# A change to a kernel

A Trainium2 kernel in raw Bass. Each change is traced through the code before it is run; then its result is given, and at the end why.

## The inputs

From the reference program:

~~~python
D_MODEL = 2048
BATCH = 1
SEQ = 256
DEPTH = 1
DEC_BATCH = 1
DEC_SEQ = 64
PAST_LEN = 128
CHUNK = 64
N_PAST_CHUNKS = 8
A_REACH = N_PAST_CHUNKS * CHUNK
HEAD_DIM = 128
H_A = 8
H_B = 8
W_A = H_A * HEAD_DIM
W_B = H_B * HEAD_DIM
REL_CLIP = 128
N_REL = 2 * REL_CLIP + 1
D_FF = 4 * D_MODEL
D_PLE = 256
Q_BLOCK = 128
RMS_EPS = 1e-6
D_IN = 3 * W_A + 3 * W_B + H_B + 2 * D_MODEL
SPLITS = [int(s) for s in np.cumsum([W_A, W_A, W_A, W_B, W_B, W_B, H_B, D_MODEL])]
SCALE = HEAD_DIM ** -0.5
NEG = -1e30
kernel_name = 'hybrid_chunkband_fox_stream_step'
_drawn_inputs = setup_inputs
def setup_inputs(seed: int = 0) -> dict:
    key = jax.random.key(seed)
    ks = jax.random.split(key, 32)
    f32 = jnp.float32
    la = min(A_REACH, PAST_LEN)
    def nrm(k, shape, scale=1.0):
        return jax.random.normal(k, shape, f32) * scale
    def gain(k, shape):
        return 1.0 + 0.05 * jax.random.normal(k, shape, f32)
    return {
        'x_prompt': nrm(ks[0], (BATCH, SEQ, D_MODEL)),
        'x_sample': nrm(ks[1], (DEC_BATCH, DEC_SEQ, D_MODEL)),
        'p_prompt': nrm(ks[2], (DEPTH, BATCH, SEQ, D_PLE)),
        'p_sample': nrm(ks[3], (DEPTH, DEC_BATCH, DEC_SEQ, D_PLE)),
        'cache_a_k': nrm(ks[4], (DEPTH, DEC_BATCH, la, H_A, HEAD_DIM)),
        'cache_a_v': nrm(ks[5], (DEPTH, DEC_BATCH, la, H_A, HEAD_DIM)),
        'cache_b_k': nrm(ks[6], (DEPTH, DEC_BATCH, PAST_LEN, H_B, HEAD_DIM)),
        'cache_b_v': nrm(ks[7], (DEPTH, DEC_BATCH, PAST_LEN, H_B, HEAD_DIM)),
        'cache_b_logf': jax.nn.log_sigmoid(3.0 + nrm(ks[8], (DEPTH, DEC_BATCH, PAST_LEN, H_B))),
        'g_mix': gain(ks[9], (DEPTH, D_MODEL)),
        'w_in': nrm(ks[10], (DEPTH, D_MODEL, D_IN), D_MODEL ** -0.5),
        'b_f': 3.0 + 0.5 * jax.random.normal(ks[11], (DEPTH, H_B), f32),
        'rel_bias': nrm(ks[12], (DEPTH, H_A, N_REL), 0.1),
        'w_a_proj': nrm(ks[13], (DEPTH, W_A, D_MODEL), W_A ** -0.5),
        'w_b_proj': nrm(ks[14], (DEPTH, W_B, D_MODEL), W_B ** -0.5),
        'w_o': nrm(ks[15], (DEPTH, D_MODEL, D_MODEL), D_MODEL ** -0.5),
        'g_mlp': gain(ks[16], (DEPTH, D_MODEL)),
        'w_up': nrm(ks[17], (DEPTH, D_MODEL, D_FF), D_MODEL ** -0.5),
        'w_down': nrm(ks[18], (DEPTH, D_FF, D_MODEL), D_FF ** -0.5),
        'g_ple': gain(ks[19], (DEPTH, D_MODEL)),
        'w_ple_gate': nrm(ks[20], (DEPTH, D_MODEL, D_MODEL), D_MODEL ** -0.5),
        'w_ple_proj': nrm(ks[21], (DEPTH, D_PLE, D_MODEL), D_PLE ** -0.5),
        'g_final': gain(ks[22], (D_MODEL,)),
    }
def setup_inputs(seed=0):
    import zlib
    import numpy as np
    out = dict(_drawn_inputs(seed))
    spreads = {}
    factors = {'cache_b_logf': 20.643, 'rel_bias': 7.67, 'g_ple': 22.38}
    for name, (base, spread) in spreads.items():
        noise = np.random.default_rng([zlib.crc32(name.encode()), seed]).standard_normal(out[name].shape)
        drawn = base * np.exp(spread * noise) if base else spread * noise
        out[name] = __import__('jax').numpy.asarray(drawn.astype(out[name].dtype))
    for name, factor in factors.items():
        out[name] = (out[name] * factor).astype(out[name].dtype)
    return out
~~~

## The kernel

This version passes the check below. Parts that the changes do not touch are left out, as marked.

~~~python
import numpy as np
import concourse.bass as bass
from concourse import mybir
F32 = mybir.dt.float32
F32R = mybir.dt.float32r
ALU = mybir.AluOpType
ACT = mybir.ActivationFunctionType
AX_X = mybir.AxisListType.X
P = 128
D_MODEL = 2048
HEADS = 8
HD = 128
PAST = 128
NEW = 64
SEQ = 256
TOK = NEW + SEQ
KEYS = PAST + TOK
KB = D_MODEL // P
D_FF = 4 * D_MODEL
QUARTERS = D_FF // D_MODEL
D_PLE = 256
CHUNK = 64
SLAB_KB = 8
SLAB = SLAB_KB * P
SLOTS = 4
EPS = 1e-6
SCALE = HD ** -0.5
NEG = -1e30
REL_CLIP = 128
BIAS_ROW = 384
S0, S1 = 0, PAST + NEW
P0, P1, P2 = S1, S1 + P, S1 + P + SEQ
UNITS = 2 * HEADS
T_UNIT = 0
T_MERGE = T_UNIT + 3 * UNITS
T_OUT = T_MERGE + 3 * KB
T_FF = T_OUT + KB
T_PLE = T_FF + QUARTERS * 2 * KB
T_GATE = T_PLE + 2
T_END = T_GATE + KB
MIX, MLP, PLE, FINAL = range(4)
HEAD = 3
HEAD_SLABS = [2 * t for t in range(HEAD)] + [2 * t + 1 for t in range(HEAD)]
HEAD_BANKS = (2, 3, 0)
X_CHUNKS = ((0, 2), (2, 2), (4, 4), (8, 4), (12, 4))
WF_STEP = 24
WF_LOW = 32
WF_COLS = WF_STEP * (KB - 1) + P
Y_ROWS = ((0, 0, P), (P, 0, P), (TOK - P, P - (TOK - 2 * P), TOK - 2 * P))
Y_BLOCKS = 4
Y_PIECES = tuple((rows, group) for group in range(KB // Y_BLOCKS) for rows in range(len(Y_ROWS)))
Y_BANKS = (0, 1, 2, 3, 7, 4 + T_GATE % 2, 4 + (T_GATE + KB - 1) % 2)
class Panel:
    def __init__(self, first, stride=0, turn=0):
        self.first, self.stride, self.turn = first, stride, turn
        self.half = first % 2
    def plus(self, n):
        return Panel(self.first + n, self.stride, self.turn)
    def count(self, per=1, add=0):
        fixed = per * self.first + add
        return fixed + self.turn * (per * self.stride) if self.stride else fixed
    def loads(self):
        fixed = 16 * (self.first // 2 + 1)
        return fixed + self.turn * (8 * self.stride) if self.stride else fixed
class Unit:
    def __init__(self, head, mixer):
        self.head, self.mixer = head, mixer
    def count(self, per=1, add=0):
        return self.head * (2 * per) + (per * self.mixer + add)
def hybrid_layer(nc, io):
    from contextlib import ExitStack
    with ExitStack() as ctx:
        def sb(name, shape, dt=F32):
            return ctx.enter_context(nc.sbuf_tensor(name, shape, dt))
        def sem(name):
            return ctx.enter_context(nc.semaphore(name))
        def under(name, shape, dt=F32):
            guard = nc.sbuf_tensor(name, shape, dt)
            t = guard.__enter__()
            guard.__exit__(None, None, None)
            return t
# ... lines 82 to 100 left out
        ssq = sb("ssq", [P, TOK])
        sq = sb("sq", [P, TOK])
        eps = sb("eps", [P, 1])
        neg_max = sb("neg_max", [P, 3])
# ... lines 105 to 116 left out
        f_keys = sb("f_keys", [P, KEYS])
        probs = sb("probs", [P, P2])
        probs_t = sb("probs_t", [P, 512])
        logf = sb("logf", [HEADS, KEYS])
        f_sum = f_keys
        banks = ctx.enter_context(nc.psum_tensor("banks", [P, 8, 512], F32))
        SCORES, SAMPLE, VALUES, TURNED = 4, 5, 6, 7
        SUMS = VALUES
        GATE_BANK = 4
        FORGET = SAMPLE
        o_acc = banks[:, SAMPLE, S1:S1 + TOK]
        bias_rows = nc.dram_tensor("bias_rows", [HEADS, P, 2 * P], F32).ap()
        f_rows = nc.dram_tensor("f_rows", [HEADS, KEYS], F32).ap()
        def blk(t, n, count=1):
            return t[:, bass.ds(n * TOK, count * TOK)]
        def tm(n, count=1):
            return tmp[:, n * TOK:(n + count) * TOK]
        def squares(c):
            return ple_part[:, c * 4 * TOK:(c + 1) * 4 * TOK]
        def gain(which, n):
            return gains[:, bass.ds(n + which * KB, 1)]
        def f32(ap):
            return ap.bitcast(F32)
        def wf_part(low):
            first = WF_LOW * low
            pieces = wf[:, first:first + WF_STEP * (KB - 1) + HEADS]
            return bass.AP(tensor=pieces.tensor, offset=pieces.offset, ap=[pieces.ap[0], [WF_STEP, KB], [1, HEADS]])
# ... lines 144 to 146 left out
        s_wlo = sem("slab_lo_ready")
        s_mul = sem("slab_multiplied")
        s_acc = sem("acc_read")
# ... lines 150 to 184 left out
        s_fact = sem("forget_step_scalar")
        s_fst = sem("forget_sums_stored")
        s_brow = sem("bias_rows_stored")
        s_ld = [sem(f"unit_inputs_loaded{m}") for m in range(2)]
# ... lines 189 to 213 left out
        def acc_count(t, add=1):
            return t.count(1, add - (2 if t.first >= T_GATE else 0))
        def token_half(t, half):
            return t[:, half * (TOK // 2):(half + 1) * (TOK // 2)]
        def y_piece(n, at_bank):
            rows, group = Y_PIECES[n]
            first, at, count = Y_ROWS[rows]
            cols = slice(group * Y_BLOCKS * P, (group + 1) * Y_BLOCKS * P)
            if at_bank:
                return banks[at:at + count, Y_BANKS[n % len(Y_BANKS)], 0:Y_BLOCKS * P]
            return y_rows[at:at + count, rows * D_MODEL + cols.start:rows * D_MODEL + cols.stop]
        def by_engine(n, e):
            return (n + 1 - e) // 2
        def after(eng, s, value):
            if not isinstance(value, int) or value > 0:
                eng.wait_ge(s, value)
        def stand(eng, s, value):
            eng.wait_ge(s, value)
            eng.sem_inc(s_pass, 1)
# ... lines 233 to 235 left out
            def load_x(c):
                first, blocks = X_CHUNKS[c]
                cols = slice(first * TOK, (first + blocks) * TOK)
                sp.dma_start(h[:, cols], io["x_t"][:, cols]).then_inc(s_x[c], 16)
            def load_slab(s, slot):
                sp.dma_start(w_raw[:, slot, :], s).then_inc(s_slab[slot], 16)
# ... lines 242 to 268 left out
        def _(pe):
# ... lines 270 to 291 left out
            def token_sums(n, value):
                pe.wait_ge(s_ssq, value)
                nc.tensor.matmul(banks[:, SUMS, 0:TOK], ones[:, :], ssq[:, :], start=True, stop=True).then_inc(s_sum, 1)
            def scores(u):
                m = u.mixer
                q, k, v = q_t[m], k_t[m], v_t[m]
                pe.wait_ge(s_acc, u.count(3, T_UNIT + 3))
                pe.wait_ge(s_ld[m], u.head * 80 + 80)
                after(pe, s_logit, u.count(2))
                after(pe, s_olo, u.count())
                after(pe, s_vcopy, u.count())
                nc.tensor.matmul(banks[:, SCORES, 0:P], q[:, NEW:NEW + P], k[:, S1:S1 + P], start=True, stop=True)
                nc.tensor.matmul(banks[:, SCORES, P:P + SEQ], q[:, NEW + P:TOK], k[:, S1:KEYS], start=True, stop=True)
                nc.tensor.matmul(banks[:, SAMPLE, S0:S1], q[:, 0:P], k[:, 0:S1], start=True, stop=True)
                for j in range(3):
                    tr = nc.tensor.transpose(banks[:, VALUES, j * HD:(j + 1) * HD], v[:, j * P:(j + 1) * P], ident[:, :])
                tr.then_inc(s_score, 1)
            def turn(u):
                pe.wait_ge(s_prob, u.count(3, 3))
                after(pe, s_tcopy, u.count())
                b = banks[:, TURNED, :]
                nc.tensor.transpose(b[:, 0:P], probs[:, 0:P], ident[:, :])
                nc.tensor.transpose(b[:, NEW:NEW + P], probs[:, NEW:NEW + P], ident[:, :])
                nc.tensor.transpose(b[:, P:2 * P], probs[:, P0:P1], ident[:, :])
                nc.tensor.transpose(b[:, 2 * P:3 * P], probs[:, P1:P1 + P], ident[:, :])
                nc.tensor.transpose(b[:, 3 * P:4 * P], probs[:, P1 + P:P2], ident[:, :]).then_inc(s_turn, 1)
            def attend(u):
                pe.wait_ge(s_tcopy, u.count(1, 1))
                pe.wait_ge(s_vcopy, u.count(1, 1))
                pe.wait_ge(s_logit, u.count(2, 2))
                vc = v_cache[u.mixer]
                new, first, second = (v_rows[:, j * HD:(j + 1) * HD] for j in range(3))
                nc.tensor.matmul(o_acc[:, 0:NEW], vc[:, :], probs_t[:, 0:NEW], start=True, stop=False)
                nc.tensor.matmul(o_acc[:, 0:NEW], new, probs_t[:, NEW:P], start=False, stop=True)
                nc.tensor.matmul(o_acc[:, NEW:NEW + P], first, probs_t[:, P:2 * P], start=True, stop=True)
                nc.tensor.matmul(o_acc[:, NEW + P:TOK], first, probs_t[:, 2 * P:3 * P], start=True, stop=False)
                nc.tensor.matmul(o_acc[:, NEW + P:TOK], second, probs_t[:, 3 * P:4 * P], start=False, stop=True).then_inc(s_pv, 1)
            def mix_in(t, between=None, bank_read=False):
                multiply(t, x_hi, x_lo, between=between, bank_read=bank_read)
            def unit(t, before):
                mix_in(t)
                if before:
                    scores(before)
                mix_in(t.plus(1))
                mix_in(t.plus(2), between=(lambda: turn(before)) if before else None)
                if before:
                    attend(before)
            def merge(t, first=False):
                multiply(t, o_hi, o_lo, s_olo if first else None, UNITS, second=2 + t.half)
            def head_step(t, k, slot):
                out = banks[:, HEAD_BANKS[t], 0:TOK]
                ws, xs = slice(k % SLAB_KB * P, (k % SLAB_KB + 1) * P), slice(k * TOK, (k + 1) * TOK)
                nc.tensor.matmul(out, w_hi[:, slot, ws], x_hi[:, xs], start=k == 0, stop=False)
                nc.tensor.matmul(out, w_hi[:, slot, ws], x_lo[:, xs], start=False, stop=False)
                return nc.tensor.matmul(out, w_lo[:, slot, ws], x_hi[:, xs], start=False, stop=k == KB - 1)
            def forget_step(k):
                out, ws, xs = banks[:, FORGET, 0:TOK], slice(k * WF_STEP, k * WF_STEP + P), slice(k * TOK, (k + 1) * TOK)
                nc.tensor.matmul(out, wf[:, ws], x_hi[:, xs], start=k == 0, stop=False)
                nc.tensor.matmul(out, wf[:, ws], x_lo[:, xs], start=False, stop=k == KB - 1)
            pe.wait_ge(s_wf_lo, 1)
            for half in range(2):
                for t in range(HEAD):
# ... lines 354 to 364 left out
                    if s == HEAD + 1:
                        pe.wait_ge(s_const, 3)
                        token_sums(0, 1)
            unit(Panel(T_UNIT + 3), Unit(0, 0))
            with pe.Fori(1, HEADS) as i:
                t = Panel(T_UNIT, 6, i)
                unit(t, Unit(i - 1, 1))
                unit(t.plus(3), Unit(i, 0))
            last = Unit(HEADS - 1, 1)
            mix_in(Panel(T_MERGE), between=lambda: scores(last))
            mix_in(Panel(T_MERGE + 1), between=lambda: turn(last))
# ... lines 376 to 389 left out
            def up(t, first=False):
                multiply(t, x_hi, x_lo, s_xlo if first else None, 2 * KB)
            def down(t, quarter):
                multiply(t, o_hi, o_lo, None if t.half == (T_FF + 1) % 2 else s_olo, quarter * KB + 2 * KB)
# ... lines 394 to 425 left out
            def gate(t, between=None):
                multiply(t, x_hi, x_lo, between=between, base=GATE_BANK)
# ... lines 428 to 433 left out
            def turn_piece(n):
                rows, group = Y_PIECES[n]
                first = Y_ROWS[rows][0]
                for j in range(Y_BLOCKS):
                    block = group * Y_BLOCKS + j
                    src = h[:, block * TOK + first:block * TOK + first + P]
                    tr = nc.tensor.transpose(banks[:, Y_BANKS[n % len(Y_BANKS)], j * P:(j + 1) * P], src, ident[:, :])
                tr.then_inc(s_turned_y, 1)
# ... lines 442 to 448 left out
            for rows, (first, at, count) in enumerate(Y_ROWS):
                out = banks[:, SUMS, rows:rows + 1]
                nc.tensor.matmul(out, ssq[:, first:first + P], ones[:, 0:1], start=True, stop=False)
                mm = nc.tensor.matmul(out, sq[:, first:first + P], ones[:, 0:1], start=False, stop=True)
            mm.then_inc(s_sum, 1)
            for n in range(ready_pieces, len(Y_PIECES)):
# ... lines 455 to 463 left out
        def _(act):
            def split_weights(t, halves=(0, 1)):
                for half in halves:
                    slot = 2 * t.half + half
                    act.wait_ge(s_slab[slot], t.loads())
                    after(act, s_mul, t.count(2, half - SLOTS + 1))
                    nc.scalar.activation(w_hi[:, slot, :], w_raw[:, slot, :], ACT.Copy).then_inc(s_whi, 1)
            def split_slab(s):
                act.wait_ge(s_slab[s % SLOTS], 16 * (s // SLOTS + 1))
                after(act, s_mul, s - SLOTS + 1)
                nc.scalar.activation(w_hi[:, s % SLOTS, :], w_raw[:, s % SLOTS, :], ACT.Copy).then_inc(s_whi, 1)
            def root(n):
                act.wait_ge(s_sum, n)
                nc.scalar.activation(mean[:, :], banks[:, SUMS, 0:TOK], ACT.Sqrt, bias=eps[:, :], scale=1.0 / D_MODEL).then_inc(s_root, 1)
            def ready_root():
                nc.scalar.activation(unused[:, :], ones[:, 0:1], ACT.Sqrt)
            def load_unit(u):
                m, i = u.mixer, u.head
                after(act, s_score, u.count(1, -1))
                after(act, s_logit, u.count(2, -2))
                after(act, s_pv, u.count(1, -1))
                def head(t):
                    return t[bass.ds(i, 1)].rearrange("a p n -> (a p) n")
                if m == 0:
                    rows = head(bias_rows)
                    act.dma_start(bias[0][:, 0:S1], rows[:, 0:S1]).then_inc(s_ld[0], 16)
                    act.dma_start(bias[0][:, P0:P1], rows[:, P:2 * P]).then_inc(s_ld[0], 16)
                    act.dma_start(bias[0][:, P1:P2], rows[:, :]).then_inc(s_ld[0], 16)
                else:
                    after(act, s_bias[1], i * 3)
                    act.dma_start(f_keys[:, :], f_rows[bass.ds(i, 1), :].broadcast_to([P, KEYS])).then_inc(s_ld[1], 16)
                    act.dma_start(f_query[:, 1:3], bass.AP(tensor=f_rows.tensor, offset=i * KEYS + S1,
                                                           ap=[[1, P], [P, 2]]),
                                  allow_slow_non_contiguous=True).then_inc(s_ld[1], 16)
                    act.dma_start(f_query[0:NEW, 0:1], bass.AP(tensor=f_rows.tensor, offset=i * KEYS + PAST,
                                                               ap=[[1, NEW], [1, 1]]),
                                  allow_slow_non_contiguous=True).then_inc(s_ld[1], 16)
                act.dma_start(k_t[m][:, 0:PAST], head(io["k_cache_t"][m])).then_inc(s_ld[m], 16)
                act.dma_start(v_cache[m][:, :], head(io["v_cache"][m])).then_inc(s_ld[m], 16)
            def store_kv(u):
                m, i = u.mixer, u.head
                act.wait_ge(s_acc, u.count(3, T_UNIT + 3))
                for j, src in ((0, k_t[m][:, PAST:KEYS]), (1, v_t[m][:, NEW:NEW + TOK])):
                    out = io["kv_t"][2 * m + j][bass.ds(i, 1)].rearrange("a p n -> (a p) n")
                    act.dma_start(out, src).then_inc(s_kv[m], 16)
            def exps(u):
                act.wait_ge(s_score, u.count(1, 1))
                after(act, s_pv, u.count())
                nc.scalar.activation(v_rows[:, :], banks[:, VALUES, 0:3 * HD], ACT.Copy).then_inc(s_vcopy, 1)
                after(act, s_inv, u.count())
                for n, (rows, c, a, b) in enumerate(((P, 1, P0, P1), (P, 2, P1, P2), (NEW, 0, S0, S1))):
                    act.wait_ge(s_max, u.count(3, n + 1))
                    nc.scalar.activation(probs[0:rows, a:b], probs[0:rows, a:b], ACT.Exp, bias=neg_max[0:rows, c:c + 1],
                                         accum_out=exp_sum[0:rows, c:c + 1]).then_inc(s_exp, 1)
            def copy_turned(u):
                act.wait_ge(s_turn, u.count(1, 1))
                after(act, s_pv, u.count())
                nc.scalar.activation(probs_t[:, :], banks[:, TURNED, :], ACT.Copy).then_inc(s_tcopy, 1)
            def split_output(u):
                stand(act, s_pv, u.count(1, 1))
                nc.scalar.activation(blk(o_hi, u.head + HEADS * u.mixer), o_acc, ACT.Copy).then_inc(s_ohi, 1)
            act.dma_start(wf_raw[:, :], io["w_forget"]).then_inc(s_wf, 16)
            quarter_cols = SLAB // 2
            act.dma_start(w_raw[:, 0, 0:quarter_cols], io["w_slabs"][0][:, 0:quarter_cols]).then_inc(s_first, 16)
            act.dma_start(w_raw[:, 0, quarter_cols:SLAB], io["w_slabs"][0][:, quarter_cols:SLAB]).then_inc(s_slab[0], 16)
            act.dma_start(b_f[:, :], io["b_f"]).then_inc(s_forget, 16)
            act.dma_start(logf[:, 0:PAST], io["logf_cache_t"]).then_inc(s_forget, 16)
            act.wait_ge(s_const, 3)
            ready_root()
            act.wait_ge(s_wf, 16)
            act.wait_ge(s_zero, 2)
            nc.scalar.activation(wf_part(0), wf_blocks, ACT.Copy).then_inc(s_wf_hi, 1)
            act.wait_ge(s_small, 16)
            for c, (first, blocks) in enumerate(X_CHUNKS):
                act.wait_ge(s_x[c], 16)
                for n in range(first, first + blocks):
                    nc.scalar.activation(blk(x_hi, n), blk(h, n), ACT.Copy, scale=gain(MIX, n)).then_inc(s_xhi, 1)
                if c == 0:
                    act.wait_ge(s_first, 16)
                    nc.scalar.activation(w_hi[:, 0, 0:quarter_cols], w_raw[:, 0, 0:quarter_cols], ACT.Copy).then_inc(s_first_hi, 1)
                elif c == 1:
                    act.wait_ge(s_slab[0], 16)
                    nc.scalar.activation(w_hi[:, 0, quarter_cols:SLAB], w_raw[:, 0, quarter_cols:SLAB], ACT.Copy).then_inc(s_whi, 1)
                elif c == 2:
                    split_slab(1)
                    split_slab(2)
            split_slab(3)
            def square(c):
                nc.scalar.activation(squares(c), blk(h, 4 * c, 4), ACT.Square).then_inc(s_sqa, 1)
            square(0)
            square(1)
            split_slab(4)
            square(2)
            square(3)
            split_slab(5)
            rel = io["rel_rows"]
            act.dma_start(bias_rows, bass.AP(tensor=rel.tensor, offset=P - 1, ap=[[BIAS_ROW, HEADS], [-1, P], [1, 2 * P]])).then_inc(s_brow, 16)
            act.dma_start(io["rolled"][0], io["cache_a_k"][PAST - CHUNK:PAST, :]).then_inc(s_out, 16)
            act.dma_start(io["rolled"][1], io["cache_a_v"][PAST - CHUNK:PAST, :]).then_inc(s_out, 16)
            split_weights(Panel(3))
            root(1)
            act.wait_ge(s_xlo, KB)
            act.wait_ge(s_ssq, 1)
            act.wait_ge(s_mul, HEAD + 1)
            nc.scalar.activation(tm(5)[0:HEADS], banks[WF_LOW:WF_LOW + HEADS, FORGET, 0:TOK], ACT.Copy).then_inc(s_flow, 1)
            act.wait_ge(s_brow, 16)
            load_unit(Unit(0, 0))
            split_weights(Panel(4), (0,))
            act.wait_ge(s_fdve, 3)
            nc.scalar.activation(tm(3)[0:HEADS], tm(2)[0:HEADS], ACT.Exp, scale=-1.0).then_inc(s_fact, 1)
            split_weights(Panel(4), (1,))
            act.wait_ge(s_fdve, 4)
            nc.scalar.activation(tm(5)[0:HEADS], tm(4)[0:HEADS], ACT.Ln).then_inc(s_fact, 1)
            act.wait_ge(s_fdve, 14)
            act.dma_start(io["logf_t"], logf[:, PAST:KEYS]).then_inc(s_out, 16)
            act.dma_start(f_rows, f_sum[0:HEADS, :]).then_inc(s_fst, 16)
            def unit(t, before, this):
                split_weights(t.plus(2))
                load_unit(this)
                store_kv(before)
                exps(before)
                split_weights(t.plus(3))
                split_weights(t.plus(4), (0,))
                copy_turned(before)
                split_weights(t.plus(4), (1,))
                split_output(before)
            act.wait_ge(s_fst, 16)
            unit(Panel(T_UNIT + 3), Unit(0, 0), Unit(0, 1))
            with act.Fori(1, HEADS) as i:
                t = Panel(T_UNIT, 6, i)
                unit(t, Unit(i - 1, 1), Unit(i, 0))
                unit(t.plus(3), Unit(i, 0), Unit(i, 1))
            def sigmoid(t, src, dst):
                act.wait_ge(s_acc, acc_count(t))
                nc.scalar.activation(tm(dst), tm(src), ACT.Sigmoid).then_inc(s_gate, 1)
            def merged(n):
                stand(act, s_merged, n + 1)
                nc.scalar.activation(blk(m_hi, n), tm(4), ACT.Copy).then_inc(s_mhi, 1)
            def merge(t, n):
                split_weights(t.plus(2))
                sigmoid(t, 0, 1)
                split_weights(t.plus(3))
                sigmoid(t.plus(1), 2, 3)
                split_weights(t.plus(4))
                merged(n)
            last = Unit(HEADS - 1, 1)
            t = Panel(T_MERGE)
            split_weights(t.plus(2), (0,))
            store_kv(last)
            exps(last)
            split_weights(t.plus(2), (1,))
            sigmoid(t, 0, 1)
            split_weights(t.plus(3), (0,))
            copy_turned(last)
            split_weights(t.plus(3), (1,))
            sigmoid(t.plus(1), 2, 3)
            split_output(last)
            split_weights(t.plus(4))
            merged(0)
            merge(Panel(T_MERGE + 3), 1)
            act.wait_ge(s_olo, UNITS)
            act.wait_ge(s_kv[0], 32 * HEADS)
            act.wait_ge(s_kv[1], 32 * HEADS)
            act.dma_start(h[:, :], io["x_t"]).then_inc(s_h, 16)
            with act.Fori(1, KB // 2) as i:
                t = Panel(T_MERGE, 6, i)
                merge(t, i * 2)
                merge(t.plus(3), i * 2 + 1)
            def residual(t, n, which):
                stand(act, s_acc, acc_count(t))
                nc.scalar.activation(blk(x_hi, n), blk(h, n), ACT.Copy, scale=gain(which, n)).then_inc(s_xhi, 1)
            with act.Fori(0, KB // 2) as i:
                for j in range(2):
                    t = Panel(T_OUT + j, 2, i)
                    split_weights(t.plus(2))
                    residual(t, i * 2 + j, MLP)
            def hidden(t, number, n):
                split_weights(t.plus(2))
                stand(act, s_sqr, number + 1)
                nc.scalar.activation(blk(o_hi, n), tm(1), ACT.Copy).then_inc(s_ohi, 1)
            act.wait_ge(s_mul, 2 * T_FF)
            act.wait_ge(s_xlo, 2 * KB)
            act.dma_start(tm(4, 2), io["p_t"]).then_inc(s_p, 16)
            ready_root()
            split_weights(Panel(T_FF + 2))
            root(2)
            act.wait_ge(s_sqr, 1)
            nc.scalar.activation(blk(o_hi, 0), tm(1), ACT.Copy).then_inc(s_ohi, 1)
            act.wait_ge(s_p, 16)
            nc.scalar.activation(m_hi[:, 0:2 * TOK], tm(4, 2), ACT.Copy).then_inc(s_mhi, 1)
            hidden(Panel(T_FF + 1), 1, 1)
            with act.Fori(1, KB // 2) as i:
                for j in range(2):
                    hidden(Panel(T_FF + j, 2, i), i * 2 + j, i * 2 + j)
            with act.Fori(0, KB // 2) as i:
                for j in range(2):
                    split_weights(Panel(T_FF + KB + j + 2, 2, i))
            with act.Fori(1, QUARTERS - 1) as quarter:
                with act.Fori(0, KB // 2) as i:
                    for j in range(2):
                        hidden(Panel(T_FF + j, 2, quarter * KB + i), quarter * KB + i * 2 + j, i * 2 + j)
                with act.Fori(0, KB // 2) as i:
                    for j in range(2):
                        split_weights(Panel(T_FF + KB + j + 2, 2, quarter * KB + i))
            tq = T_FF + (QUARTERS - 1) * 2 * KB
            with act.Fori(0, KB // 2) as i:
                for j in range(2):
                    hidden(Panel(tq + j, 2, i), i * 2 + (QUARTERS - 1) * KB + j, i * 2 + j)
            with act.Fori(0, KB // 2) as i:
                for j in range(2):
                    t = Panel(tq + KB + j, 2, i)
                    split_weights(t.plus(2))
                    residual(t, i * 2 + j, PLE)
            for s in range(4):
                act.wait_ge(s_mul, 2 * T_PLE + s + 1)
                g = 4 * (1 - s % 2)
                nc.scalar.activation(ple_part[:, s * 4 * TOK:(s + 1) * 4 * TOK].rearrange("p (n t) -> p n t", n=4),
                                     banks[:, g:g + 4, 0:TOK], ACT.Copy).then_inc(s_pread, 1)
                split_weights(Panel(T_PLE + 2 + s // 2), (s % 2,))
            root(3)
            def gate(t, n, ahead):
                if ahead:
                    split_weights(t.plus(2))
                sigmoid(t, 0, 1)
                stand(act, s_sq, n + (2 * KB + 1))
                nc.scalar.activation(blk(h, n), blk(h, n), ACT.Copy, scale=gain(FINAL, n)).then_inc(s_hg, 1)
            with act.Fori(0, KB // 2 - 1) as i:
                for j in range(2):
# ... lines 692 to 710 left out
        def _(dve):
            def split_weights(t, halves=(0, 1)):
                for half in halves:
                    slot = 2 * t.half + half
                    dve.wait_ge(s_whi, t.count(2, half + 1))
                    nc.vector.tensor_tensor(w_lo[:, slot, :], w_raw[:, slot, :], f32(w_hi[:, slot, :]), ALU.subtract).then_inc(s_wlo, 1)
            def summed(t, base=0):
                dve.wait_ge(s_mul, t.count(2, 2))
                return banks[:, base + t.half, 0:TOK]
            def inverse_rms(n):
                dve.wait_ge(s_root, n)
                nc.vector.reciprocal(rstd[:, :], mean[:, :]).then_inc(s_rstd, 1)
                dve.wait_ge(s_rstd, n)
            def split_input(n, which, number):
                dve.wait_ge(s_xhi, number + 1)
                nc.vector.scalar_tensor_tensor(out=blk(x_lo, n), in0=blk(h, n), scalar=gain(which, n), in1=f32(blk(x_hi, n)),
                                               op0=ALU.mult, op1=ALU.subtract).then_inc(s_xlo, 1)
            def evacuate(t, u, what, acc=None):
                acc = summed(t) if acc is None else acc
                m = u.mixer
                after(dve, s_score, u.count(1, -1))
                if what == 0:
                    nc.vector.scalar_tensor_tensor(out=q_t[m][:, :], in0=acc, scalar=SCALE, in1=rstd[:, :],
                                                   op0=ALU.mult, op1=ALU.mult).then_inc(s_acc, 1)
                    return
                after(dve, s_kv[m], u.head * 32)
                out = k_t[m][:, PAST:KEYS] if what == 1 else v_t[m][:, NEW:NEW + TOK]
                nc.vector.tensor_tensor(out, acc, rstd[:, :], ALU.mult).then_inc(s_acc, 1)
            def logits(u):
                m = u.mixer
                dve.wait_ge(s_score, u.count(1, 1))
                dve.wait_ge(s_bias[m], u.head * (2 + m) + (2 + m))
                after(dve, s_turn, u.count())
                nc.vector.tensor_tensor(probs[:, P0:P2], banks[:, SCORES, 0:P2 - P0], bias[m][:, P0:P2], ALU.add).then_inc(s_logit, 1)
                nc.vector.tensor_tensor(probs[0:NEW, S0:S1], banks[0:NEW, SAMPLE, S0:S1], bias[m][0:NEW, S0:S1], ALU.add).then_inc(s_logit, 1)
                for n, (rows, c, a, b) in enumerate(((P, 1, P0, P1), (P, 2, P1, P2), (NEW, 0, S0, S1))):
                    if n != 1:
                        dve.wait_ge(s_logit, u.count(2, 1 + (n == 2)))
                    nc.vector.tensor_reduce(neg_max[0:rows, c:c + 1], probs[0:rows, a:b], AX_X, ALU.max, negate=True).then_inc(s_max, 1)
            def invert(u):
                dve.wait_ge(s_exp, u.count(3, 3))
                after(dve, s_prob, u.count(3))
                nc.vector.reciprocal(inv_sum[:, :], exp_sum[:, :]).then_inc(s_inv, 1)
            def split_output(u):
                dve.wait_ge(s_ohi, u.count(1, 1))
                n = u.head + HEADS * u.mixer
                nc.vector.tensor_tensor(blk(o_lo, n), o_acc, f32(blk(o_hi, n)), ALU.subtract).then_inc(s_olo, 1)
            def split_slab(s):
                dve.wait_ge(s_whi, s + 1)
                nc.vector.tensor_tensor(w_lo[:, s % SLOTS, :], w_raw[:, s % SLOTS, :], f32(w_hi[:, s % SLOTS, :]), ALU.subtract).then_inc(s_wlo, 1)
            nc.vector.memset(exp_sum[:, :], 1.0).then_inc(s_zero, 1)
            nc.vector.memset(eps[:, :], EPS).then_inc(s_eps, 1)
            nc.vector.memset(f32(wf[:, :]), 0.0).then_inc(s_zero, 1)
            dve.wait_ge(s_small, 16)
            dve.wait_ge(s_wf_hi, 1)
            nc.vector.tensor_tensor(wf_part(1), wf_blocks, f32(wf_part(0)), ALU.subtract).then_inc(s_wf_lo, 1)
            quarter_cols = SLAB // 2
            for c, (first, blocks) in enumerate(X_CHUNKS):
                for n in range(first, first + blocks):
                    split_input(n, MIX, n)
                if c == 0:
                    dve.wait_ge(s_first_hi, 1)
                    nc.vector.tensor_tensor(w_lo[:, 0, 0:quarter_cols], w_raw[:, 0, 0:quarter_cols], f32(w_hi[:, 0, 0:quarter_cols]),
                                            ALU.subtract).then_inc(s_first_lo, 1)
                elif c == 1:
                    dve.wait_ge(s_whi, 1)
                    nc.vector.tensor_tensor(w_lo[:, 0, quarter_cols:SLAB], w_raw[:, 0, quarter_cols:SLAB], f32(w_hi[:, 0, quarter_cols:SLAB]),
                                            ALU.subtract).then_inc(s_wlo, 1)
                elif c == 2:
                    split_slab(1)
                    split_slab(2)
            split_slab(3)
            dve.wait_ge(s_sqa, 2)
            nc.vector.tensor_tensor(squares(0), squares(0), squares(1), ALU.add).then_inc(s_sqd, 1)
            split_slab(4)
            dve.wait_ge(s_sqa, 4)
            nc.vector.tensor_tensor(squares(2), squares(2), squares(3), ALU.add).then_inc(s_sqd, 1)
            dve.wait_ge(s_sqd, 2)
            nc.vector.tensor_tensor(squares(0), squares(0), squares(2), ALU.add).then_inc(s_sqd, 1)
            split_slab(5)
            dve.wait_ge(s_sqd, 3)
            nc.vector.tensor_tensor(blk(ple_part, 0, 2), blk(ple_part, 0, 2), blk(ple_part, 2, 2), ALU.add).then_inc(s_sqd, 1)
            dve.wait_ge(s_sqd, 4)
            nc.vector.tensor_tensor(ssq[:, :], blk(ple_part, 0), blk(ple_part, 1), ALU.add).then_inc(s_ssq, 1)
            split_weights(Panel(3))
            inverse_rms(1)
            def head_sum(t):
                dve.wait_ge(s_mul, HEAD + t + 1)
                return banks[:, HEAD_BANKS[t], 0:TOK]
            lf = [tm(n)[0:HEADS] for n in range(6)]
            dve.wait_ge(s_flow, 1)
            nc.vector.tensor_tensor(lf[4], banks[0:HEADS, FORGET, 0:TOK], lf[5], ALU.add).then_inc(s_facc, 1)
            dve.wait_ge(s_facc, 1)
            nc.vector.tensor_tensor(lf[0], lf[4], rstd[0:HEADS, :], ALU.mult).then_inc(s_facc, 1)
            dve.wait_ge(s_xlo, KB)
            dve.wait_ge(s_ssq, 1)
            for m in range(2):
                nc.vector.memset(v_t[m][:, 0:NEW], 0.0).then_inc(s_zero, 1)
            nc.vector.memset(probs[NEW:P, S0:S1], 0.0).then_inc(s_zero, 1)
            evacuate(Panel(T_UNIT), Unit(0, 0), 0, head_sum(0))
            evacuate(Panel(T_UNIT + 1), Unit(0, 0), 1, head_sum(1))
            split_weights(Panel(4), (0,))
            evacuate(Panel(T_UNIT + 2), Unit(0, 0), 2, head_sum(2))
            def step(ins, n):
                ins.then_inc(s_fdve, 1)
                dve.wait_ge(s_fdve, n)
            dve.wait_ge(s_facc, 2)
            dve.wait_ge(s_forget, 32)
            step(nc.vector.tensor_scalar(lf[1], lf[0], b_f[:, 0:1], None, ALU.add), 1)
            step(nc.vector.scalar_tensor_tensor(out=lf[2], in0=lf[1], scalar=-1.0, in1=lf[1], op0=ALU.mult, op1=ALU.max), 2)
            step(nc.vector.memset(probs[0:HEADS, 0:SEQ], 1.0), 3)
            split_weights(Panel(4), (1,))
            dve.wait_ge(s_fact, 1)
            step(nc.vector.tensor_scalar(lf[4], lf[3], 1.0, None, ALU.add), 4)
            step(nc.vector.tensor_scalar(lf[0], lf[4], -1.0, None, ALU.add), 5)
            step(nc.vector.tensor_scalar(lf[2], lf[0], 1e-30, None, ALU.max), 6)
            step(nc.vector.reciprocal(lf[2], lf[2]), 7)
            dve.wait_ge(s_fact, 2)
            step(nc.vector.tensor_tensor(lf[5], lf[5], lf[2], ALU.mult), 8)
            step(nc.vector.tensor_tensor(lf[5], lf[5], lf[3], ALU.mult), 9)
            step(nc.vector.scalar_tensor_tensor(out=lf[0], in0=lf[0], scalar=0.0, in1=lf[3], op0=ALU.is_equal, op1=ALU.mult), 10)
            step(nc.vector.tensor_tensor(lf[5], lf[5], lf[0], ALU.add), 11)
            step(nc.vector.scalar_tensor_tensor(out=logf[:, PAST:KEYS], in0=lf[1], scalar=0.0, in1=lf[5], op0=ALU.min, op1=ALU.subtract), 12)
            one = probs[0:HEADS, 0:SEQ]
            step(nc.vector.tensor_tensor_scan(f_sum[0:HEADS, 0:S1], one[:, 0:S1], logf[:, 0:S1], 0.0, ALU.mult, ALU.add), 13)
            step(nc.vector.tensor_tensor_scan(f_sum[0:HEADS, S1:KEYS], one, logf[:, S1:KEYS], 0.0, ALU.mult, ALU.add), 14)
            def unit(t, before, this):
                evacuate(t, this, 0)
                split_weights(t.plus(2), (0,))
                logits(before)
                split_weights(t.plus(2), (1,))
                invert(before)
                evacuate(t.plus(1), this, 1)
                split_weights(t.plus(3))
                evacuate(t.plus(2), this, 2)
                split_weights(t.plus(4), (0,))
                split_output(before)
                split_weights(t.plus(4), (1,))
            unit(Panel(T_UNIT + 3), Unit(0, 0), Unit(0, 1))
            with dve.Fori(1, HEADS) as i:
                t = Panel(T_UNIT, 6, i)
                unit(t, Unit(i - 1, 1), Unit(i, 0))
                unit(t.plus(3), Unit(i, 0), Unit(i, 1))
            def gate_logits(t, dst, base=0):
                nc.vector.tensor_tensor(tm(dst), summed(t, base), rstd[:, :], ALU.mult).then_inc(s_acc, 1)
            def merge(t, n):
                acc = summed(t)
                dve.wait_ge(s_gate, n * 2 + 2)
                nc.vector.tensor_tensor(tm(4), acc, tm(1), ALU.mult).then_inc(s_branch, 1)
                nc.vector.tensor_tensor(tm(5), banks[:, 2 + t.half, 0:TOK], tm(3), ALU.mult).then_inc(s_acc, 1)
                dve.wait_ge(s_branch, n + 1)
                dve.wait_ge(s_acc, acc_count(t))
                nc.vector.tensor_tensor(tm(4), tm(4), tm(5), ALU.add).then_inc(s_merged, 1)
                dve.wait_ge(s_mhi, n + 1)
                nc.vector.tensor_tensor(blk(m_lo, n), tm(4), f32(blk(m_hi, n)), ALU.subtract).then_inc(s_mlo, 1)
            def merge_all(t, n):
                gate_logits(t, 0)
                split_weights(t.plus(2))
                gate_logits(t.plus(1), 2)
                split_weights(t.plus(3))
                merge(t.plus(2), n)
                split_weights(t.plus(4))
            last = Unit(HEADS - 1, 1)
            t = Panel(T_MERGE)
            split_weights(t.plus(2), (0,))
            logits(last)
            invert(last)
            gate_logits(t, 0)
            split_weights(t.plus(2), (1,))
            gate_logits(t.plus(1), 2)
            split_weights(t.plus(3))
            split_output(last)
            merge(t.plus(2), 0)
            split_weights(t.plus(4))
            merge_all(Panel(T_MERGE + 3), 1)
            with dve.Fori(1, KB // 2) as i:
                t = Panel(T_MERGE, 6, i)
                merge_all(t, i * 2)
                merge_all(t.plus(3), i * 2 + 1)
            def add_to_h(t, n):
                nc.vector.tensor_tensor(blk(h, n), summed(t), blk(h, n), ALU.add).then_inc(s_acc, 1)
            dve.wait_ge(s_h, 16)
            with dve.Fori(0, KB // 2) as i:
                for j in range(2):
                    t = Panel(T_OUT + j, 2, i)
                    add_to_h(t, i * 2 + j)
                    split_input(i * 2 + j, MLP, i * 2 + (KB + j))
                    split_weights(t.plus(2))
            def hidden(t, number, n):
                acc = summed(t)
                nc.vector.scalar_tensor_tensor(out=tm(0), in0=acc, scalar=0.0, in1=rstd[:, :],
                                               op0=ALU.max, op1=ALU.mult).then_inc(s_acc, 1)
                dve.wait_ge(s_ohi, number + (UNITS + 1))
                nc.vector.tensor_tensor(blk(o_lo, n), tm(1), f32(blk(o_hi, n)), ALU.subtract).then_inc(s_olo, 1)
            inverse_rms(2)
            hidden(Panel(T_FF), 0, 0)
            split_weights(Panel(T_FF + 2))
            dve.wait_ge(s_mhi, KB + 1)
            nc.vector.tensor_tensor(m_lo[:, 0:2 * TOK], tm(4, 2), f32(m_hi[:, 0:2 * TOK]), ALU.subtract).then_inc(s_mlo, 2)
            hidden(Panel(T_FF + 1), 1, 1)
            split_weights(Panel(T_FF + 3))
            with dve.Fori(1, KB // 2) as i:
                for j in range(2):
                    t = Panel(T_FF + j, 2, i)
                    hidden(t, i * 2 + j, i * 2 + j)
                    split_weights(t.plus(2))
            with dve.Fori(0, KB // 2) as i:
                for j in range(2):
                    t = Panel(T_FF + KB + j, 2, i)
                    add_to_h(t, i * 2 + j)
                    split_weights(t.plus(2))
            with dve.Fori(1, QUARTERS - 1) as quarter:
                with dve.Fori(0, KB // 2) as i:
                    for j in range(2):
                        t = Panel(T_FF + j, 2, quarter * KB + i)
                        hidden(t, quarter * KB + i * 2 + j, i * 2 + j)
                        split_weights(t.plus(2))
                with dve.Fori(0, KB // 2) as i:
                    for j in range(2):
                        t = Panel(T_FF + KB + j, 2, quarter * KB + i)
                        add_to_h(t, i * 2 + j)
                        split_weights(t.plus(2))
            tq = T_FF + (QUARTERS - 1) * 2 * KB
            with dve.Fori(0, KB // 2) as i:
                for j in range(2):
                    t = Panel(tq + j, 2, i)
                    hidden(t, i * 2 + (QUARTERS - 1) * KB + j, i * 2 + j)
                    split_weights(t.plus(2))
            with dve.Fori(0, KB // 2) as i:
                for j in range(2):
                    t = Panel(tq + KB + j, 2, i)
                    add_to_h(t, i * 2 + j)
                    split_input(i * 2 + j, PLE, i * 2 + (2 * KB + j))
                    split_weights(t.plus(2))
            split_weights(Panel(T_PLE + 2))
            split_weights(Panel(T_PLE + 3))
            inverse_rms(3)
            def gate(t, n, ahead):
                gate_logits(t, 0, GATE_BANK)
                if ahead:
                    split_weights(t.plus(2))
                dve.wait_ge(s_gate, n + (2 * KB + 1))
                nc.vector.tensor_tensor(tm(2), tm(1), blk(ple_part, n), ALU.mult).then_inc(s_plep, 1)
                dve.wait_ge(s_plep, n + 1)
                nc.vector.tensor_tensor(blk(h, n), blk(h, n), tm(2), ALU.add).then_inc(s_hfin, 1)
# ... lines 956 to 964 left out
            for part in range(2):
# ... lines 966 to 970 left out
                if part == 0:
                    dve.wait_ge(s_ssq, 3 * KB)
                nc.vector.tensor_tensor(token_half(sq, part), token_half(blk(h, n), part), token_half(blk(h, n), part), ALU.mult).then_inc(s_gated[3], 1)
            dve.wait_ge(s_row_root, 1)
            nc.vector.reciprocal(rstd[:, 0:len(Y_ROWS)], mean[:, 0:len(Y_ROWS)]).then_inc(s_row_rstd, 1)
# ... lines 976 to 982 left out
        def _(pool):
# ... lines 984 to 1004 left out
            def normalise(u):
                stand(pool, s_inv, u.count(1, 1))
                for rows, c, a, e in ((P, 1, P0, P1), (P, 2, P1, P2), (NEW, 0, S0, S1)):
                    nc.gpsimd.tensor_scalar(probs[0:rows, a:e], probs[0:rows, a:e], inv_sum[0:rows, c:c + 1], None, ALU.mult).then_inc(s_prob, 1)
            make_bias(Unit(0, 0))
            with pool.Fori(0, HEADS - 1) as i:
                normalise(Unit(i, 0))
                make_bias(Unit(i, 1))
                normalise(Unit(i, 1))
                make_bias(Unit(i + 1, 0))
            normalise(Unit(HEADS - 1, 0))
            make_bias(Unit(HEADS - 1, 1))
            normalise(Unit(HEADS - 1, 1))
            def add_squares(done, ready, value, blocks=KB):
                pool.wait_ge(s_sum, done + 1)
                nc.gpsimd.memset(ssq[:, :], 0.0).then_inc(s_sqp, 1)
                pool.wait_ge(s_sqp, cleared[done])
                with pool.Fori(0, blocks) as n:
                    stand(pool, s_ssq, n + (done * KB + 1))
                    stand(pool, ready, n + value)
                    nc.gpsimd.tensor_tensor(sq[:, :], blk(h, n), blk(h, n), ALU.mult).then_inc(s_sq, 1)
                    pool.wait_ge(s_sq, n + (done * KB + 1))
                    nc.gpsimd.tensor_tensor(ssq[:, :], ssq[:, :], sq[:, :], ALU.add).then_inc(s_ssq, 1)
            cleared = {done: 1 + done for done in range(3)}
            add_squares(0, s_acc, T_OUT + 1)
# ... lines 1030 to 1035 left out
def slabs_of(w):
    rows, cols = w.shape
    s = w.reshape(rows // SLAB, SLAB_KB, P, cols // P, P).transpose(3, 0, 2, 1, 4)
    return s.reshape(cols // P, rows // SLAB, P, SLAB)
def kernel(**inputs):
# ... lines 1041 to 1047 left out
    def put(first, panels):
        slabs[2 * first:2 * first + 2 * len(panels)] = panels.reshape(-1, P, SLAB)
    w_forget = w_in[:, 6 * wa:6 * wa + HEADS].reshape(KB, P, HEADS).transpose(1, 0, 2).reshape(P, KB * HEADS)
    qkv = slabs_of(w_in[:, 0:6 * wa]).reshape(2, 3, HEADS, 2, P, SLAB)
    put(T_UNIT, qkv.transpose(2, 0, 1, 3, 4, 5).reshape(-1, 2, P, SLAB))
    gates = slabs_of(w_in[:, 6 * wa + HEADS:]).reshape(2, KB, 2, P, SLAB)
    merge = np.stack([slabs_of(a["w_a_proj"][0])[:, 0], slabs_of(a["w_b_proj"][0])[:, 0]], 1)
# ... lines 1055 to 1065 left out
    def by_block(sample, prompt):
        t = np.concatenate([sample.reshape(NEW, -1), prompt.reshape(SEQ, -1)], 0)
        return np.ascontiguousarray(t.T.reshape(-1, P, TOK).transpose(1, 0, 2).reshape(P, -1))
    gains = np.stack([a["g_mix"][0], a["g_mlp"][0], a["g_ple"][0], a["g_final"]], 0)
# ... lines 1070 to 1092 left out
    io = {n: nc.dram_tensor("in_" + n, v.shape, F32, kind="ExternalInput").ap() for n, v in arrays.items()}
    io |= {n: nc.dram_tensor("out_" + n, s, F32, kind="ExternalOutput").ap() for n, s in outputs.items()}
# ... lines 1095 to 1101 left out
    def prompt(t):
        return np.ascontiguousarray(t[NEW:])[None, None]
    def sample(t):
        return np.ascontiguousarray(t[0:NEW])[None, None]
    def band(j):
        return np.concatenate([rolled[j], kv[j][0:NEW]], 0)[None, None]
# ... lines 1108 to 1111 left out
~~~

## The check

Each version is built for the chip and then run in the instruction-level simulator with its race detector on. The run must end, and the outputs must be finite and agree with the reference within bounds. A version can fail by a data race, a semaphore race, a deadlock, NaN or inf, wrong values, a read of memory that it has not written, or a refusal by the build. The simulator fills memory that was never written with NaN and refuses most reads of bytes that still belong to an earlier tile.

## Change 1, to the kernel above

~~~diff
--- before.py
+++ after.py
@@ -572,11 +572,21 @@
             act.wait_ge(s_fdve, 3)
             nc.scalar.activation(tm(3)[0:HEADS], tm(2)[0:HEADS], ACT.Exp, scale=-1.0).then_inc(s_fact, 1)
             split_weights(Panel(4), (1,))
+            split_weights(Panel(5))
+            store_kv(Unit(0, 0))
+            exps(Unit(0, 0))
             act.wait_ge(s_fdve, 4)
             nc.scalar.activation(tm(5)[0:HEADS], tm(4)[0:HEADS], ACT.Ln).then_inc(s_fact, 1)
+            split_weights(Panel(6))
             act.wait_ge(s_fdve, 14)
+            act.dma_start(f_rows, f_sum[0:HEADS, :]).then_inc(s_fst, 16)
             act.dma_start(io["logf_t"], logf[:, PAST:KEYS]).then_inc(s_out, 16)
-            act.dma_start(f_rows, f_sum[0:HEADS, :]).then_inc(s_fst, 16)
+            split_weights(Panel(7), (0,))
+            copy_turned(Unit(0, 0))
+            act.wait_ge(s_fst, 16)
+            load_unit(Unit(0, 1))
+            split_weights(Panel(7), (1,))
+            split_output(Unit(0, 0))
             def unit(t, before, this):
                 split_weights(t.plus(2))
                 load_unit(this)
@@ -587,8 +597,6 @@
                 copy_turned(before)
                 split_weights(t.plus(4), (1,))
                 split_output(before)
-            act.wait_ge(s_fst, 16)
-            unit(Panel(T_UNIT + 3), Unit(0, 0), Unit(0, 1))
             with act.Fori(1, HEADS) as i:
                 t = Panel(T_UNIT, 6, i)
                 unit(t, Unit(i - 1, 1), Unit(i, 0))
@@ -818,22 +826,33 @@
             dve.wait_ge(s_forget, 32)
             step(nc.vector.tensor_scalar(lf[1], lf[0], b_f[:, 0:1], None, ALU.add), 1)
             step(nc.vector.scalar_tensor_tensor(out=lf[2], in0=lf[1], scalar=-1.0, in1=lf[1], op0=ALU.mult, op1=ALU.max), 2)
-            step(nc.vector.memset(probs[0:HEADS, 0:SEQ], 1.0), 3)
-            split_weights(Panel(4), (1,))
+            step(nc.vector.memset(sq[0:HEADS, 0:SEQ], 1.0), 3)
             dve.wait_ge(s_fact, 1)
             step(nc.vector.tensor_scalar(lf[4], lf[3], 1.0, None, ALU.add), 4)
             step(nc.vector.tensor_scalar(lf[0], lf[4], -1.0, None, ALU.add), 5)
             step(nc.vector.tensor_scalar(lf[2], lf[0], 1e-30, None, ALU.max), 6)
             step(nc.vector.reciprocal(lf[2], lf[2]), 7)
+            split_weights(Panel(4), (1,))
+            logits(Unit(0, 0))
+            split_weights(Panel(5), (0,))
+            evacuate(Panel(T_UNIT + 3), Unit(0, 1), 0)
+            invert(Unit(0, 0))
+            split_weights(Panel(5), (1,))
             dve.wait_ge(s_fact, 2)
             step(nc.vector.tensor_tensor(lf[5], lf[5], lf[2], ALU.mult), 8)
             step(nc.vector.tensor_tensor(lf[5], lf[5], lf[3], ALU.mult), 9)
             step(nc.vector.scalar_tensor_tensor(out=lf[0], in0=lf[0], scalar=0.0, in1=lf[3], op0=ALU.is_equal, op1=ALU.mult), 10)
             step(nc.vector.tensor_tensor(lf[5], lf[5], lf[0], ALU.add), 11)
             step(nc.vector.scalar_tensor_tensor(out=logf[:, PAST:KEYS], in0=lf[1], scalar=0.0, in1=lf[5], op0=ALU.min, op1=ALU.subtract), 12)
-            one = probs[0:HEADS, 0:SEQ]
+            one = sq[0:HEADS, 0:SEQ]
             step(nc.vector.tensor_tensor_scan(f_sum[0:HEADS, 0:S1], one[:, 0:S1], logf[:, 0:S1], 0.0, ALU.mult, ALU.add), 13)
             step(nc.vector.tensor_tensor_scan(f_sum[0:HEADS, S1:KEYS], one, logf[:, S1:KEYS], 0.0, ALU.mult, ALU.add), 14)
+            evacuate(Panel(T_UNIT + 4), Unit(0, 1), 1)
+            split_weights(Panel(6))
+            evacuate(Panel(T_UNIT + 5), Unit(0, 1), 2)
+            split_weights(Panel(7), (0,))
+            split_output(Unit(0, 0))
+            split_weights(Panel(7), (1,))
             def unit(t, before, this):
                 evacuate(t, this, 0)
                 split_weights(t.plus(2), (0,))
@@ -846,7 +865,6 @@
                 split_weights(t.plus(4), (0,))
                 split_output(before)
                 split_weights(t.plus(4), (1,))
-            unit(Panel(T_UNIT + 3), Unit(0, 0), Unit(0, 1))
             with dve.Fori(1, HEADS) as i:
                 t = Panel(T_UNIT, 6, i)
                 unit(t, Unit(i - 1, 1), Unit(i, 0))
~~~

### Trace

1. The diff, hunk by hunk.
- ACT: after the second half of `split_weights(Panel(4))` come `split_weights(Panel(5))`, `store_kv`, `exps` of Unit(0,0), the Ln, `split_weights(Panel(6))`, the `s_fdve` 14 wait and the `f_rows` store (now ahead of `logf_t`). Then come `Panel(7)` half 0, `copy_turned`, the `s_fst` wait, `load_unit(Unit(0,1))`, `Panel(7)` half 1 and `split_output`.
- ACT: the peeled `unit(Panel(T_UNIT + 3), ...)` and its separate `s_fst` wait go.
- DVE: the ones for the scans move from `probs[0:8, 0:256]` to `sq[0:8, 0:256]`. `split_weights(Panel(4),(1,))`, `logits`, the Panel 5 splits, the evacuation of panel 3 and `invert` go between forget steps 7 and 8. Panels 4 and 5 are evacuated, panels 6 and 7 are split and `split_output` follows step 14.
- DVE: the peeled `unit` goes.

2. Are all items of the removed units still present? ACT's old call did splits 5, 6, 7(0), 7(1), `load_unit(0,1)`, `store_kv`, `exps`, `copy_turned`, `split_output`. Each appears once. DVE's old call did evacuations 3, 4, 5, splits 5, 6, 7, `logits`, `invert`, `split_output`; each appears once. The loops still start at i=1 with `Panel(T_UNIT, 6, i)`, so ACT next splits panel 8. The totals of `s_whi`, `s_wlo`, `s_acc`, `s_ohi` and `s_pass` are unchanged.

3. Are increments still in count order? ACT raises `s_whi` for slabs 9, 10, 11, 12, 13, 14, 15; DVE raises `s_wlo` in the same order, waiting on 10 through 16. `s_acc` goes 4, 5, 6 for panels 3, 4, 5. `s_fdve` stays 1 to 14, each step followed by its own wait. Each of these is raised by one engine in program order, so a count names one instruction.

4. Ones in `sq`. The memset covers 8 partitions by 256 fp32, inside `[P, TOK]` with TOK 320. Step 3 waits `s_fdve` 3, and the scans at 13 and 14 read it much later on the same engine. Printed later writers of `sq` are the pool squares, behind `pool.wait_ge(s_sum, done + 1)` and `stand(pool, ready, ...)` with `s_acc` at 97 or more, and DVE's own final part. An `s_acc` above 4 postdates the scans on DVE's queue, for panel 4 onward. Both scan inputs start at partition 0, as does the output. `make_bias` is partly left out, so any use of `sq` there cannot be examined.

5. Was moving away from `probs` enough? `logits` now writes `probs` before the scans, then ACT exponentiates and Pool normalises it. With `one = sq[0:HEADS, 0:SEQ]` no forget step touches `probs`. The zeros of `probs[NEW:P, S0:S1]` are written before all this and `logits` writes only rows 0 to 63 there.

6. Forget values across the insertion. Step 4 writes `lf[4]`; ACT's Ln waits `s_fdve` 4 and writes `lf[5]`. DVE reads `lf[5]` only after `dve.wait_ge(s_fact, 2)`. The inserted calls write `w_lo`, `probs`, `neg_max`, `q_t[1]` and `inv_sum`. Could one of these share bytes with `tmp`? The allocation lines are left out. In the passing code `gate_logits(t, 0)` writes `tm(0)` while ACT and Pool may still work on `probs`, `inv_sum` and the last unit, so those are live together with `tmp`. `q_t[1]` is not settled by that. The wait `s_xlo` KB and `s_ssq` 1, which guards reuse of early storage, precedes its new write too.

7. Deadlock around the Ln. ACT: split 5 needs `s_mul` 7 and 8, that is panel 3 multiplied. PE does panel 3 from slabs 6 and 7, already split by both engines. `exps` needs `s_score` 1 and `s_max` 1 to 3. PE's `scores` needs `s_acc` 3, `s_ld[0]` 80; both are produced before this region (`load_unit(Unit(0, 0))` precedes the Exp). DVE's `logits` needs `s_score` 1 and `s_bias[0]` 2, and sits before any wait on `s_fact` 2. So `s_max` arrives, then the exps finish, and the Ln finds `s_fdve` 4 already reached. DVE's `invert` needs `s_exp` 3, raised before the Ln. No cycle.

8. PE at panels 4 and 5. Panel 4 needs `s_wlo` 10, split by DVE before `logits`, and the release of bank 0 at `s_acc` 3. Panel 5 needs bank 1, released by `evacuate(Panel(T_UNIT + 3), ...)`, which waits `s_mul` 8. `turn` inside panel 5 needs `s_prob` 3, from Pool after `s_inv` 1. `invert` precedes `split_weights(Panel(5), (1,))`, and slab 10 is split before `invert`, so either half of the panel is reachable. `multiply` is left out; only its role is used here.

9. ACT from the Ln onward. Split 6 needs `s_mul` 9 and 10, from panel 4. Slabs 12 and 13 reuse raw slots 0 and 1, whose slabs 8 and 9 DVE has already consumed. Does the wait for `s_fdve` 14 depend on something ACT gives later? Steps 8 to 14 need only `s_fact` 2, already raised. Split 7(0) needs `s_mul` 11, from the first half of panel 5, reachable by step 8, and raw slot 2 freed by DVE's slab 10, already passed. `copy_turned` needs `s_turn` 1. Split 7(1) needs `s_mul` 12, and `split_output` needs `s_pv` 1, from `attend` after `s_tcopy` 1, `s_vcopy` 1 and `s_logit` 2. DVE's second half of 7 waits `s_whi` 16 after `split_output`, which waits `s_ohi` 1; ACT issues slab 15 first and then the output. Consistent.

10. `f_keys` is also `f_sum`. Loading Unit(0,1) overwrites it and reads DRAM `f_rows`. The Trainium skill's DMA page says that two DMAs are not ordered by sharing a queue and that only the full semaphore count shows data landed. `act.wait_ge(s_fst, 16)` stands before `load_unit(Unit(0, 1))`, covering both the SBUF overwrite and the DRAM read. The swapped `logf_t` store only reads `logf`, which has no later writer printed.

11. Late load of Unit(0,1). Consumers are `make_bias(Unit(0,1))` on Pool, `scores(Unit(0,1))`, which waits `s_ld[1]` 80, and `attend(Unit(0,1))`, behind it on PE. Pool does `normalise(Unit(0,0))` first, independent of that load. All work of Unit(0,0) on PE is independent of it too. DVE writes `k_t[1][:, PAST:KEYS]` while the load fills columns 0 to 127: disjoint.

12. PSUM. FORGET is bank 5, also SAMPLE. DVE's read of it ends before `s_acc` 3; is ACT's? DVE waits `s_flow` 1 before its `lf[4]` add, so ACT's read precedes `s_acc` 3, and `scores` follows that. VALUES is bank 6, shared with SUMS; `root(1)` precedes `rstd` and therefore `s_acc` 1. `logits` reads banks 4 and 5 while ACT reads 6 and PE writes 0 or 1. The Trainium skill's PSUM page calls for guarding by bank and quadrant. `attend` writes bank 5 only after `s_logit` 2, and DVE's o_acc read follows ACT's through `s_ohi`. No pair is left open.

13. Same-engine reads. The reduces in `logits` wait on `s_logit` 1 and 2; `invert` waits on ACT. Step 8 reads `lf[2]`, covered by the wait after step 7. The VectorE page's warning that the DRAIN does not cover a read-after-write is met here.

14. Forecast: a pass. The riskiest new access is Unit(0,0)'s softmax in `probs` amid the forget chain, closed by `one = sq[0:HEADS, 0:SEQ]`; next is the overwrite of `f_keys`, closed by `act.wait_ge(s_fst, 16)`. The remainder of doubt is the left-out allocations and `make_bias`.

Verdict before the run: it passes the check (chance of passing: 87 in 100).

### Result

The version failed with a data race.

~~~text
PsumBankConflict: PSUM bank conflict (core 0): PE WRITE(banks) and the earlier DVE READ(banks) both use PSUM bank 1, partitions 0-31, and nothing orders them: the earlier instruction is DVE instruction #59 and engine PE is only synchronized with DVE instructions through #58.
Prior Instruction I-3921 : DVE TensorScalarPtr wait:S[slab_multiplied]>=8 out=[dt.float32@q_t1_set:[[320, 128], [1, 320]]] in=[dt.float32@banks_set+512:[[4096, 128], [1, 320]], 0.08838834764831845, dt.float32@rstd_set:[[320, 128], [1, 320]]] op0=AluOpType.mult reverse0=False op1=AluOpType.mult reverse1=False apply_transpose=False is_tensor_scalar_addr=False is_scalar_tensor_tensor=True is_tensor_tensor_scan=False negate_second_output=False  update:S[acc_read]++1
Current Instruction I-447 :  PE Matmult wait:S[slab_lo_ready]>=11 out=[dt.float32@banks_set+512:[[4096, 128], [1, 320]]] in=[dt.float32r@x_hi_set:[[5120, 128], [1, 320]], dt.float32r@w_hi_set+2048:[[4096, 128], [1, 128]]] start_tensor_calc=True stop_tensor_calc=False tile_size=(128, 128) tile_position=(0, 0) 
~~~

## Trying a fix

The message pairs PE's first matmul of panel 5, waiting `slab_lo_ready` >= 11 and reading `w_hi` at +2048 (slot 2, slab 10), with DVE instruction #59, the `q_t1` evacuation of panel 3 waiting `slab_multiplied` >= 8. Both panels are odd, so both use bank 1. PE is synchronized with DVE only through #58. The change put `split_weights(Panel(5), (0,))` before `evacuate(Panel(T_UNIT + 3), Unit(0, 1), 0)`, so slab 10's `s_wlo` increment, the eleventh, releases the matmul before the bank is read. `unit` evacuates first, which makes that increment carry the release. Restoring that order needs no additional wait. Panels 6 and 7 already follow the evacuations of panels 4 and 5; panel 4 is covered by the `s_acc` 3 wait in `scores`.

~~~diff
--- before.py
+++ after.py
@@ -835,6 +835,6 @@
             split_weights(Panel(4), (1,))
             logits(Unit(0, 0))
+            evacuate(Panel(T_UNIT + 3), Unit(0, 1), 0)
             split_weights(Panel(5), (0,))
-            evacuate(Panel(T_UNIT + 3), Unit(0, 1), 0)
             invert(Unit(0, 0))
             split_weights(Panel(5), (1,))
~~~

The increment that lets panel 5 start now follows the bank 1 read on DVE's queue, so PE's `s_wlo` 11 wait orders the pair. The evacuation needs `s_mul` 8, from slabs 6 and 7 split earlier, and PE already passed panel 3 to give `logits` its `s_score`; no cycle arises and no count changes. The remaining risk is a hidden second conflict in left-out allocations or `make_bias`, which is modest beside the direct match. Chance of passing: 88 in 100.

The patched version passed the check.

The run confirms the cause and the swap: the conflict is gone and no second fault appeared, in the simulator only, as the patched version was not run on a chip. The patch cures the fault with no added wait. It gives up only the issue of slab 10's split ahead of panel 3's evacuation; the rest of the change stays. A wait on PE for `s_acc` 4 before panel 5 would also order the pair, since the fourth increment is panel 3's evacuation; the swap does it without another wait.

## Why change 1 failed

The deciding rule is the Trainium skill's PSUM page: guard by bank and quadrant. Before the change, `unit` ran `evacuate(t, this, 0)` ahead of `split_weights(t.plus(2), (0,))`, so one count said both that the slab was split and that the bank was empty. A chip is exposed too: that page gives error 1004 and mostly wrong data for a colliding read, and a late read would find panel 5's partial sum.

The trace in hindsight. Step 8 went wrong: "Panel 5 needs bank 1, released by `evacuate(Panel(T_UNIT + 3), ...)`". It named the right pair but no semaphore that carries the release to PE; the release was assumed. Step 3 had already listed the slab increments, yet the evacuation was never placed among them.

The printed code pointed to the gap. `mix_in` has `bank_read=False` by default. PE's `unit` has one printed `s_acc` wait, in `scores`, for 3 here. It cannot cover the fourth evacuation. `multiply` is left out, but the message shows that no wait in it ordered this matmul after instruction #59. In DVE's `unit`, `merge_all` and `gate`, and in the loops that call `add_to_h` and `hidden`, the order is to empty a bank before splitting the panel two ahead. The peeled start of the merges is an exception: `split_weights(t.plus(2), (0,))` stands before `gate_logits(t, 0)`. There PE's `attend(last)`, ahead of the merge, waits on `s_tcopy`, which ACT's `copy_turned(last)` raises only after `sigmoid(t, 0, 1)` has waited on `s_acc` for that evacuation.

Step 12's "No pair is left open" is false for the same reason.

To carry over. When a hand-interleaved schedule moves a split ahead of an evacuation, find which increment tells PE that the bank has been read. With banks alternating by panel parity, the evacuation of panel t must precede the split that releases panel t+2, unless a separate wait such as the `s_acc` wait in `scores` covers it.
